# A change to a kernel

A Trainium2 kernel in raw Bass. Each change is traced through the code before it is run; then its result is given, and at the end why.

## The inputs

From the reference program:

~~~python
D_MODEL = 1024
BATCH = 1
SEQ = 256
DEPTH = 2
N_MEM = 256
N_MIXERS = 2
N_CONV_LAYERS = (DEPTH + 1) // 2
N_NSA_LAYERS = DEPTH // 2
CONV_WIDTH = 3
NSA_HEADS = 16
NSA_HEAD_DIM = D_MODEL // NSA_HEADS
NSA_KV_GROUPS = 4
NSA_HPG = NSA_HEADS // NSA_KV_GROUPS
CMP_BLOCK = 32
CMP_STRIDE = 16
CMP_HIDDEN = 2 * NSA_HEAD_DIM
SEL_BLOCK = 64
SEL_TOPK = 16
SEL_FORCE = 1.0e4
WINDOW = 512
Q_BLOCK = 128
XATTN_HEADS = 4
XATTN_HEAD_DIM = 128
XATTN_WIDTH = XATTN_HEADS * XATTN_HEAD_DIM
MIX_WIDTH = D_MODEL + XATTN_WIDTH
CONV_IN_WIDTH = 3 * D_MODEL + XATTN_WIDTH
NSA_IN_WIDTH = (NSA_HEADS * NSA_HEAD_DIM + 6 * NSA_KV_GROUPS * NSA_HEAD_DIM
                + 3 * NSA_HEADS + XATTN_WIDTH)
FFN_HIDDEN = ((8 * D_MODEL + 3 * 256 - 1) // (3 * 256)) * 256
REL_BUCKETS = 32
REL_MAX_DIST = 128
RMS_EPS = 1e-6
NEG = -1e30
kernel_name = "hybrid_shortconv_nsa_interleaved"
_drawn_inputs = setup_inputs
def setup_inputs(seed: int = 0) -> dict:
    key = jax.random.key(seed)
    ks = jax.random.split(key, 24)
    nrm = lambda k, shape, fan_in: jax.random.normal(k, shape, jnp.float32) * (fan_in ** -0.5)
    gain = lambda k, shape: 1.0 + 0.1 * jax.random.normal(k, shape, jnp.float32)
    return {
        "x": jax.random.normal(ks[0], (BATCH, SEQ, D_MODEL), jnp.float32),
        "mem": jax.random.normal(ks[1], (BATCH, N_MEM, D_MODEL), jnp.float32),
        "norm_mix_g": gain(ks[2], (DEPTH, D_MODEL)),
        "norm_mem_g": gain(ks[3], (DEPTH, D_MODEL)),
        "norm_ffn_g": gain(ks[4], (DEPTH, D_MODEL)),
        "norm_final_g": gain(ks[5], (D_MODEL,)),
        "w_in_conv": nrm(ks[6], (N_CONV_LAYERS, D_MODEL, CONV_IN_WIDTH), D_MODEL),
        "conv_w": nrm(ks[7], (N_CONV_LAYERS, CONV_WIDTH, D_MODEL), CONV_WIDTH),
        "w_in_nsa": nrm(ks[8], (N_NSA_LAYERS, D_MODEL, NSA_IN_WIDTH), D_MODEL),
        "cmp_pos_k": 0.1 * jax.random.normal(ks[9], (N_NSA_LAYERS, CMP_BLOCK, NSA_HEAD_DIM), jnp.float32),
        "cmp_w1_k": nrm(ks[10], (N_NSA_LAYERS, CMP_BLOCK * NSA_HEAD_DIM, CMP_HIDDEN), CMP_BLOCK * NSA_HEAD_DIM),
        "cmp_w2_k": nrm(ks[11], (N_NSA_LAYERS, CMP_HIDDEN, NSA_HEAD_DIM), CMP_HIDDEN),
        "cmp_pos_v": 0.1 * jax.random.normal(ks[12], (N_NSA_LAYERS, CMP_BLOCK, NSA_HEAD_DIM), jnp.float32),
        "cmp_w1_v": nrm(ks[13], (N_NSA_LAYERS, CMP_BLOCK * NSA_HEAD_DIM, CMP_HIDDEN), CMP_BLOCK * NSA_HEAD_DIM),
        "cmp_w2_v": nrm(ks[14], (N_NSA_LAYERS, CMP_HIDDEN, NSA_HEAD_DIM), CMP_HIDDEN),
        "rel_bias": 0.5 * jax.random.normal(ks[15], (REL_BUCKETS, NSA_HEADS), jnp.float32),
        "w_mem_kv": nrm(ks[16], (DEPTH, D_MODEL, 2 * XATTN_WIDTH), D_MODEL),
        "w_out": nrm(ks[17], (DEPTH, MIX_WIDTH, D_MODEL), MIX_WIDTH),
        "w_ffn_in": nrm(ks[18], (DEPTH, D_MODEL, 2 * FFN_HIDDEN), D_MODEL),
        "w_ffn_out": nrm(ks[19], (DEPTH, FFN_HIDDEN, D_MODEL), FFN_HIDDEN),
    }
def setup_inputs(seed=0):
    import zlib
    import numpy as np
    out = dict(_drawn_inputs(seed))
    spreads = {}
    factors = {'norm_mem_g': 5.544,
     'cmp_pos_k': 64.0,
     'cmp_pos_v': 3.762,
     'cmp_w1_k': 4.014,
     'cmp_w2_k': 3.787,
     'rel_bias': 2.959}
    for name, (base, spread) in spreads.items():
        noise = np.random.default_rng([zlib.crc32(name.encode()), seed]).standard_normal(out[name].shape)
        drawn = base * np.exp(spread * noise) if base else spread * noise
        out[name] = __import__('jax').numpy.asarray(drawn.astype(out[name].dtype))
    for name, factor in factors.items():
        out[name] = (out[name] * factor).astype(out[name].dtype)
    return out
~~~

## The kernel

This version passes the check below. Parts that the changes do not touch are left out, as marked.

~~~python
from contextlib import ExitStack
import numpy as np
import concourse.bass as bass
from concourse import mybir
ALU = mybir.AluOpType
ACT = mybir.ActivationFunctionType
AX_X = mybir.AxisListType.X
F32 = mybir.dt.float32
F32R = mybir.dt.float32r
P = 128
D, S, M = 1024, 256, 256
KT = D // P
TT = S // P
XH = 4
H, G, HPG, DK = 16, 4, 4, 64
MIXT = (D + XH * P) // P
FT = 2816 // P
CB, CS = 32, 16
NC = (S - CB) // CS + 1
BUCKETS = 32
CHUNK = 8 * P
RING = 6
RAW = RING // 2
AHEAD = 5
# ... lines 25 to 31 stand in the diff
PARTS = [("mem_k0", 4), ("mem_v0", 4), ("xq0", 4), ("conv", 3 * KT), ("out0", MIXT), ("ffn0", 3 * FT),
         ("mem_k1", 4), ("mem_v1", 4), ("cmp_k", 2), ("kq0", 3), ("w1_k", 2), ("cmp_v", 2), ("q0", 3), ("w1_v", 2),
         ("gates", 1), ("nat_v", 4), ("kq1", 6), ("xq1", 4), ("out1", MIXT), ("ffn1", 3 * FT)]
START, TOTAL = {}, 0
for _name, _count in PARTS:
    START[_name] = TOTAL
    TOTAL += _count
COUNT = dict(PARTS)
MEM_UNITS = [("mem", a, t) for a in range(XH) for t in range(TT)]
NSA_UNITS = [[("nsa", g, t, a) for t in range(TT) for a in range(HPG)] for g in range(G)]
UNITS = MEM_UNITS + NSA_UNITS[0] + NSA_UNITS[1] + MEM_UNITS + NSA_UNITS[2] + NSA_UNITS[3]
FIRST_UNIT = [0, len(MEM_UNITS), len(UNITS)]
# ... lines 44 to 54 left out
    first, end = FIRST_UNIT[layer], FIRST_UNIT[layer + 1]
# ... lines 56 to 66 left out
def build(nc, stream, xT, memT, gains, conv_w, cmp_pos, cmp_w2, rel_bias, dist_fwd, ident, outT):
    table_dram = nc.dram_tensor("bias_by_distance", (H, 2 * S), F32, kind="Internal").ap()
    with ExitStack() as ctx:
        def sb(name, shape, dt=F32):
            return ctx.enter_context(nc.sbuf_tensor(name, shape, dt))
        def sem(name):
            return ctx.enter_context(nc.semaphore(name))
# ... lines 74 to 77 left out
        mem = sb("mem", [P, KT, M])
        n_hi = sb("n_hi", [P, KT, S], F32R)
        n_lo = sb("n_lo", [P, KT, S], F32R)
        mix_hi = sb("mix_hi", [P, MIXT, S], F32R)
        mix_lo = sb("mix_lo", [P, MIXT, S], F32R)
        m_hi, m_lo = mix_hi[:, 0:KT], mix_lo[:, 0:KT]
        sq_sum = sb("sq_sum", [P, 2, S])
# ... lines 85 to 90 stand in the diff
        ones = sb("ones", [P, P])
        idt = sb("idt", [P, P])
        eps = sb("eps", [P, 1])
        tab = sb("tab", [BUCKETS + 1, H])
        bias = sb("bias", [P, H, S])
        bias_c = sb("bias_c", [P, TT, H, NC])
        pos = sb("pos", [P, 2, CS])
        w2 = sb("w2", [P, 2, P])
        xq = sb("xq", [P, XH, S])
        mk = sb("mk", [P, XH, M])
        mv = sb("mv", [P, 2, XH * P])
        silu = sb("silu", [P, 2, S])
        hid = sb("hid", [P, 2, S])
        hid_hi = sb("hid_hi", [P, 2, S], F32R)
        hid_lo = sb("hid_lo", [P, 2, S], F32R)
        sq = [silu, hid]
# ... lines 107 to 117 left out
        vc = sb("vc", [P, G, HPG * DK])
        lc = sb("lc", [P, H, NC])
        pc = sb("pc", [P, H, 32])
# ... lines 121 to 124 left out
        fwd = att[0:BUCKETS + 1, 1].rearrange("p b s -> p (b s)")
# ... lines 126 to 130 left out
        colc = sb("colc", [P, 4, H])
        bank = [ctx.enter_context(nc.psum_tensor(f"bank{i}", [P, 512], F32)) for i in range(8)]
        raw_loaded = [sem(f"raw_loaded{i}") for i in range(RAW)]
# ... lines 134 to 141 stand in the diff
        table_copied = sem("table_copied")
        table_stored = sem("table_stored")
# ... lines 144 to 147 left out
        NORMS = ["mem0", "x0", "f0", "mem1", "x1", "f1", "end"]
        sq_ready = sem("sq_ready")
        sq_added = sem("sq_added")
        sum_ready = sem("sum_ready")
        rms_ready = sem("rms_ready")
# ... lines 153 to 164 stand in the diff
        hid_lo_ready = sem("hid_lo_ready")
        blocks_ready = sem("blocks_ready")
# ... lines 167 to 187 left out
        out_hi = sem("out_hi")
        out_lo = sem("out_lo")
# ... lines 190 to 195 stand in the diff
            return bank[2 + odd]
        def tile_target(part, j):
# ... lines 198 to 201 left out
            pair = int(part[-1])
            return (ks[:, j, pair], 1.0) if j < 2 else (q_sb[:, 4 * pair + j - 2], SCALE)
# ... lines 204 to 219 stand in the diff
                    sp.wait_ge(lo_ready, i * RAW + (slot + 1 - RAW))
                    load(i * RAW + slot, slot)
            for c in range(full * RAW, TOTAL):
                sp.wait_ge(lo_ready, c - RAW + 1)
                load(c, c % RAW)
            for m in range(KT):
                sp.wait_ge(out_ready, m + 1)
                sp.dma_start(outT[:, m], mem[:, m]).then_inc(out_stored, 16)
# ... lines 228 to 258 stand in the diff
            def split_hi(c, slot, landed, may_wait=True):
                act.wait_ge(raw_loaded[slot % RAW], landed)
                if may_wait:
                    act.wait_ge(chunk_done, c - RING + 1)
                nc.scalar.copy(w_hi[:, slot], raw[:, slot % RAW]).then_inc(hi_ready, 1)
            def split_to(end):
                while split[0] < min(end, TOTAL):
                    c = split[0]
                    split_hi(c, c % RING, 16 * (c // RAW + 1), c >= RING)
                    split[0] += 1
            def split_loop(i, k, count):
                for _ in range(count):
                    c = split[0] + k[0]
                    split_hi(i * RING + c, c % RING, i * (16 * RING // RAW) + 16 * (c // RAW + 1))
                    k[0] += 1
            tiles = [0]
            def copy_tile(c, out, scale=1.0):
                act.wait_ge(chunk_done, c + 1)
                nc.scalar.mul(out, bank[tiles[0] % 2][:, 0:S], scale).then_inc(tile_copied, 1)
                tiles[0] += 1
            def copy_tiles(part, targets):
# ... lines 280 to 320 stand in the diff
                if u[0] == "mem":
                    nc.scalar.activation(att[:, k, 0], b[:, 0:M], ACT.Exp, bias=col[:, k, 0, 0:1],
# ... lines 323 to 355 left out
            def attention(layer):
                chunk = START["out0"] if layer == 0 else START["kq1"]
                for n, beside in steps_of(layer):
# ... lines 359 to 365 left out
                    for what, *which in beside:
# ... lines 367 to 369 left out
                            act.wait_ge(lc_ready, which[0] + 1)
                            nc.scalar.activation(lc[:], lc[:], ACT.Exp).then_inc(lc_exp, 1)
# ... lines 372 to 407 stand in the diff
                k = [0]
                for j in (0, 1):
                    split_loop(i, k, 2)
                    act.wait_ge(chunk_done, i * RING + (START["conv"] + 3 * j + 2))
# ... lines 412 to 414 left out
                    nc.scalar.copy(mix_hi[:, bass.ds(i * 2 + j, 1)], conv[:, j:j + 1]).then_inc(tok_hi, 1)
            split[0] += 3 * KT
# ... lines 417 to 429 stand in the diff
                nc.scalar.copy(r_hi[:], r_raw[:]).then_inc(blocks_hi, 1)
                copy_tiles(tiles_part, [tile_target(tiles_part, j) for j in range(3)])
                split_to(START[w1] + 2 + AHEAD)
                act.wait_ge(chunk_done, START[w1] + 2)
                nc.scalar.activation(hmid[:, kv], bank[2][:, 0:G * NC], ACT.Silu).then_inc(hmid_ready, 1)
            split_to(START["gates"] + 1 + AHEAD)
            act.wait_ge(chunk_done, START["gates"] + 1)
            nc.scalar.activation(gate[:].rearrange("p t b h -> p (t b h)"), bank[6][:, 0:TT * 3 * H],
                                 ACT.Exp, scale=-1.0).then_inc(gate_exp, 1)
# ... lines 439 to 449 stand in the diff
            steps = [0]
            def link(ins):
                steps[0] += 1
                ins.then_inc(dve_step, 1)
                dve.wait_ge(dve_step, steps[0])
# ... lines 455 to 458 left out
            def split_to(end):
                while split[0] < min(end, TOTAL):
                    split_lo(split[0], split[0] % RING)
                    split[0] += 1
            def split_loop(i, k, count):
                for _ in range(count):
# ... lines 465 to 506 stand in the diff
                if u[0] == "mem":
                    if n >= 3:
                        dve.wait_ge(turned, n - 2)
                    nc.vector.reduce_max(col[:, k, 0, 0:1], b[:, 0:M], AX_X, negate=True).then_inc(max_ready, 1)
# ... lines 511 to 549 left out
            def compressed(pair):
# ... lines 551 to 557 left out
                for odd in range(2):
                    ins = nc.vector.tensor_tensor(lcs[:, :, odd], cmp_bank(odd)[:, 0:TT * HPG * NC].rearrange(
# ... lines 560 to 573 left out
            def attention(layer):
                chunk = START["out0"] if layer == 0 else START["kq1"]
                for n, beside in steps_of(layer):
# ... lines 577 to 585 left out
                    for what, *which in beside:
                        if what == "cmp_scores":
                            compressed(*which)
                        elif what == "cmp_turn":
                            pair = which[0]
                            dve.wait_ge(pcT_ready, pair + 1)
                            nc.vector.tensor_copy(pcT[:, 4 * pair:4 * pair + 4],
                                                  bank[2][:].rearrange("p (u q) -> p u q", q=P)).then_inc(pcT_copied, 1)
# ... lines 594 to 635 stand in the diff
            with dve.Fori(0, KT // 2) as i:
                k = [0]
                done = [0]
# ... lines 639 to 642 left out
                for j in (0, 1):
# ... lines 644 to 656 left out
                    nc.vector.tensor_tensor(mix_lo[:, bass.ds(ft, 1)], conv[:, j:j + 1], f32(mix_hi[:, bass.ds(ft, 1)]),
                                            ALU.subtract).then_inc(tok_lo, 1)
                    dve.wait_ge(tok_lo, ft + 1)
                assert done[0] == per
            steps[0] += per * (KT // 2)
# ... lines 662 to 672 stand in the diff
                for pair in range(2):
                    dve.wait_ge(chunk_done, START[part] + pair + 1)
                    for gg in range(2):
                        for half in range(2):
                            src = bank[4 + pair][64 * gg:64 * gg + 64, CS * half:CS * (half + NC)]
                            at = slice(64 * half, 64 * half + 64)
                            ins = nc.vector.tensor_tensor(
# ... lines 680 to 692 left out
            nc.vector.tensor_copy(kc[:], bank[3][:, 0:G * NC].rearrange("p (g c) -> p g c", g=G))\
                .then_inc(kvc_copied, 1)
# ... lines 695 to 701 stand in the diff
                                      bank[3][0:NC, 0:G * DK].rearrange("p (g d) -> p g d", g=G))\
# ... lines 703 to 705 left out
            link(nc.vector.tensor_scalar(gate[:], gate[:], 1.0, None, ALU.add))
# ... lines 707 to 718 stand in the diff
            def three_passes(out, slot, cols, x_hi, x_lo, start, stop, **kw):
# ... lines 720 to 722 left out
            def project(c, slot, out, x_hi, x_lo, normed=None):
                pe.wait_ge(lo_ready, c + 1)
                for kt in range(KT):
                    if normed is not None:
                        pe.wait_ge(n_lo_ready, normed * KT + kt + 1)
                    ins = three_passes(out, slot, slice(kt * P, kt * P + P), x_hi[:, kt], x_lo[:, kt],
                                       kt == 0, kt == KT - 1)
                ins.then_inc(chunk_done, 1)
# ... lines 731 to 736 left out
            def project_tiles(part, x_hi, x_lo, normed=None):
                for n in range(COUNT[part]):
                    project_tile(START[part] + n, x_hi, x_lo, normed if n == 0 else None)
            def project_rows(part, x_hi, x_lo):
                pe.wait_ge(tile_copied, copied[0])
                for j in range(4):
                    c = START[part] + j
                    slot = c % RING
                    pe.wait_ge(lo_ready, c + 1)
                    for kt in (2 * j, 2 * j + 1):
                        cols = slice(kt % 2 * 512, kt % 2 * 512 + 512)
                        for t in range(TT):
                            at = slice(t * P, t * P + P)
                            nc.tensor.matmul(bank[t][:], x_hi[:, kt, at], w_hi[:, slot, cols], start=kt == 0, stop=False)
                            nc.tensor.matmul(bank[t][:], x_lo[:, kt, at], w_hi[:, slot, cols], start=False, stop=False)
                            ins = nc.tensor.matmul(bank[t][:], x_hi[:, kt, at], w_lo[:, slot, cols],
                                                   start=False, stop=kt == KT - 1)
                    ins.then_inc(chunk_done, 1)
                copied[0] += 2
# ... lines 756 to 774 stand in the diff
            def scores(n):
                u, b = UNITS[n], bank[4 + n % 2]
                if n >= 2:
                    pe.wait_ge(exp_ready if UNITS[n - 2][0] == "mem" else max_ready, n - 1)
# ... lines 779 to 888 left out
            def ffn(layer):
# ... lines 890 to 896 stand in the diff
                def down(f, parity, c, slot, first=False, last=False):
# ... lines 898 to 903 stand in the diff
                    for j in (0, 1):
                        c = base + 5 + 3 * j
                        gate_up(i * 2 + (2 + j), j, i * RING + c, c)
                        down(i * 2 + (1 + j), 1 - j, i * RING + (c + 2), c + 2)
                for f in (FT - 2, FT - 1):
                    c = base + 3 * f - 1
# ... lines 910 to 928 stand in the diff
                project(c, slot % RING, bank[j][:, 0:S], n_hi, n_lo)
# ... lines 930 to 935 stand in the diff
            with pe.Fori(1, KT // 2) as i:
                for j in (0, 1):
# ... lines 938 to 951 stand in the diff
                    project(c, c % RING, bank[4 + pair][:, 0:S], n_hi, n_lo, None if pair else normed)
            def hidden(kv, part):
                pe.wait_ge(blocks_lo, kv + 1)
                for j in range(2):
                    c = START[part] + j
                    pe.wait_ge(lo_ready, c + 1)
                    for l in range(8):
                        ll = 8 * j + l
                        ins = three_passes(bank[2][:, 0:G * NC], c % RING, slice(l * P, l * P + P),
                                           r_hi[:, ll].rearrange("p g c -> p (g c)"),
                                           r_lo[:, ll].rearrange("p g c -> p (g c)"), ll == 0, ll == CS - 1)
                    ins.then_inc(chunk_done, 1)
# ... lines 964 to 988 left out
            project_rows("nat_v", n_hi, n_lo)
            pe.wait_ge(tile_copied, copied[0])
# ... lines 991 to 997 stand in the diff
    def tiles(w):
# ... lines 999 to 1014 left out
    def ffn(i):
        w = tiles(x["w_ffn_in"][i])
        gate, up, out = w[:FT], w[FT:], by_input(x["w_ffn_out"][i])
        parts = [gate[0], up[0]]
        for f in range(1, FT):
            parts += [gate[f], up[f], out[f - 1]]
        return np.stack(parts + [out[FT - 1]])
# ... lines 1022 to 1024 left out
        "xq0": tiles(conv[:, 3 * D:]), "xq1": tiles(nsa[:, -XH * P:]),
# ... lines 1026 to 1036 left out
    for name, count in PARTS:
# ... lines 1038 to 1040 left out
    gains = np.stack([x["norm_mem_g"][0], x["norm_mix_g"][0], x["norm_ffn_g"][0],
                      x["norm_mem_g"][1], x["norm_mix_g"][1], x["norm_ffn_g"][1], x["norm_final_g"]])
# ... lines 1043 to 1072 left out
~~~

## The check

Each version is built for the chip and then run in the instruction-level simulator with its race detector on. The run must end, and the outputs must be finite and agree with the reference within bounds. A version can fail by a data race, a semaphore race, a deadlock, NaN or inf, wrong values, a read of memory that it has not written, or a refusal by the build. The simulator fills memory that was never written with NaN and refuses most reads of bytes that still belong to an earlier tile.

## Change 1, to the kernel above

~~~diff
--- before.py
+++ after.py
@@ -25,7 +25,8 @@
 EPS = 1e-6
 NEG = -1e30
 FFN_LOOPS = (FT - 4) // 2
-SMALL = 16 * 7
+CONSTS = 7
+SMALL = 16 * 6
 XSCALE = float(P) ** -0.5
 SCALE = float(DK) ** -0.5
 DIST0 = S
@@ -85,6 +86,7 @@
         rms = sb("rms", [P, S])
         rstd = sb("rstd", [P, S])
         mem_rstd = sb("mem_rstd", [P, M])
+        mem_rcol = sb("mem_rcol", [P, TT])
         normed = sb("normed", [P, 2, S])
         gain = sb("gain", [P, 7, KT])
         taps = sb("taps", [P, 3, KT])
@@ -134,8 +136,9 @@
         hi_ready = sem("hi_ready")
         lo_ready = sem("lo_ready")
         chunk_done = sem("chunk_done")
+        gain_loaded = sem("gain_loaded")
         x_loaded = sem("x_loaded")
-        mem_loaded = sem("mem_loaded")
+        mem_loaded = [sem(f"mem_loaded{i}") for i in range(2)]
         small_loaded = sem("small_loaded")
         consts_set = sem("consts_set")
         table_ready = sem("table_ready")
@@ -153,12 +156,18 @@
         normed_ready = sem("normed_ready")
         n_hi_ready = sem("n_hi_ready")
         n_lo_ready = sem("n_lo_ready")
+        bank_done = sem("bank_done")
         residual_added = sem("residual_added")
+        rcol_ready = sem("rcol_ready")
+        rcol_copied = sem("rcol_copied")
+        mk_copied = sem("mk_copied")
         tile_copied = sem("tile_copied")
         c_copied = sem("c_copied")
         tok_ready = sem("tok_ready")
         tok_hi = sem("tok_hi")
         tok_lo = sem("tok_lo")
+        gate_scaled = sem("gate_scaled")
+        up_scaled = sem("up_scaled")
         silu_ready = sem("silu_ready")
         hid_ready = sem("hid_ready")
         hid_hi_ready = sem("hid_hi_ready")
@@ -190,6 +199,7 @@
         def f32(ap):
             return ap.bitcast(F32)
         SUMMED = ["mem0", "x0", "f0", "x1", "f1", "end"]
+        ADDS = KT // 2
         def norm_source(name):
             return mem if name.startswith("mem") else h
         def cmp_bank(odd):
@@ -204,16 +214,16 @@
         block = ctx.enter_context(nc.Block())
         @block.sync
         def _(sp):
-            sp.dma_start(mem[:], memT).then_inc(mem_loaded, 16)
-            sp.dma_start(gain[:], gains).then_inc(small_loaded, 16)
-            sp.dma_start(h[:], xT).then_inc(x_loaded, 16)
+            sp.dma_start(gain[:], gains).then_inc(gain_loaded, 16)
+            for i in range(2):
+                half = slice(i * KT // 2, (i + 1) * KT // 2)
+                sp.dma_start(mem[:, half], memT[:, half]).then_inc(mem_loaded[i], 16)
             def load(c, slot):
                 sp.dma_start(raw[:, slot], stream[c]).then_inc(raw_loaded[slot], 16)
-            for tile, src in ((taps, conv_w), (idt, ident), (pos, cmp_pos), (w2, cmp_w2), (fwd, dist_fwd)):
-                sp.dma_start(tile if tile is fwd else tile[:], src).then_inc(small_loaded, 16)
-            sp.dma_start(tab[0:BUCKETS, :], rel_bias).then_inc(small_loaded, 16)
             for c in range(RAW):
                 load(c, c)
+                if c == 1:
+                    sp.dma_start(h[:], xT).then_inc(x_loaded, 16)
             full = TOTAL // RAW
             with sp.Fori(1, full) as i:
                 for slot in range(RAW):
@@ -228,31 +238,21 @@
             sp.wait_ge(out_stored, 16 * KT)
         @block.gpsimd
         def _(pool):
+            pool.dma_start(tab[0:BUCKETS, :], rel_bias).then_inc(small_loaded, 16)
+            for tile, src in ((fwd, dist_fwd), (idt[:], ident), (taps[:], conv_w), (pos[:], cmp_pos), (w2[:], cmp_w2)):
+                pool.dma_start(tile, src).then_inc(small_loaded, 16)
             for n, (tile, value) in enumerate(((ones, 1.0), (eps, EPS), (vpad, 0.0),
-                                               (tab[BUCKETS:BUCKETS + 1, :], NEG), (pc, 0.0), (vc, 0.0))):
+                                               (bias_c, NEG), (tab[BUCKETS:BUCKETS + 1, :], NEG), (pc, 0.0),
+                                               (vc, 0.0))):
                 if n:
                     pool.wait_ge(consts_set, n)
                 nc.gpsimd.memset(tile if tile.shape[0] == 1 else tile[:], value).then_inc(consts_set, 1)
-            def sum_of_squares(k):
-                for m in range(1, KT // 2):
-                    n = k * (KT // 2) + m
-                    pool.wait_ge(sq_ready, n + 1)
-                    if m == 1 and k:
-                        pool.wait_ge(sum_ready, k)
-                    first = sq[0] if m == 1 else sq_sum
-                    if m > 1:
-                        pool.wait_ge(sq_added, n - 1 - k)
-                    nc.gpsimd.tensor_tensor(sq_sum[:], first[:], sq[m % 2][:], ALU.add).then_inc(sq_added, 1)
-            sum_of_squares(0)
-            sum_of_squares(1)
             pool.wait_ge(table_copied, 1)
             pool.dma_start(table_dram, tab_row).then_inc(table_stored, 16)
             pool.wait_ge(table_stored, 16)
             rows = bass.AP(tensor=table_dram.tensor, offset=DIST0 - (P - 1), ap=[[1, P], [2 * S, H], [1, S]])
             pool.dma_start(bias[:], rows).then_inc(bias_loaded, 16)
             pool.wait_ge(bias_loaded, 16)
-            for k in range(2, len(SUMMED)):
-                sum_of_squares(k)
         @block.scalar
         def _(act):
             split = [0]
@@ -280,41 +280,48 @@
                 for n, target in enumerate(targets):
                     split_to(START[part] + n + 1 + AHEAD)
                     copy_tile(START[part] + n, *target)
-            def copy_rows(part, outs):
+            def copy_rows(part, outs, factors=(1.0, 1.0)):
                 split_to(START[part] + 4 + AHEAD)
                 act.wait_ge(chunk_done, START[part] + 4)
                 for t, out in enumerate(outs):
-                    nc.scalar.copy(out, bank[t][:]).then_inc(tile_copied, 1)
+                    nc.scalar.mul(out, bank[t][:], factors[t]).then_inc(tile_copied, 1)
             squares = [0]
-            hi_norms = [0]
+            his = [0]
+            normed_tiles = [0]
+            def gained(name):
+                src, hi = (mem, m_hi) if name.startswith("mem") else (h, n_hi)
+                act.wait_ge(gain_loaded, 16)
+                for m in range(KT):
+                    if name == "mem0":
+                        act.wait_ge(mem_loaded[m // (KT // 2)], 16)
+                    elif name != "mem1":
+                        act.wait_ge(residual_added, KT // 2 * (SUMMED.index(name) - 2) + m // 2 + 1)
+                    nc.scalar.mul(hi[:, m], src[:, m], gain[:, NORMS.index(name), m:m + 1]).then_inc(n_hi_ready, 1)
+                    his[0] += 1
             def square(name):
                 src, k = norm_source(name), SUMMED.index(name)
-                if True:
-                    for m in range(KT // 2):
-                        n = squares[0]
-                        if name == "mem0":
-                            act.wait_ge(mem_loaded, 16)
-                        elif name == "x0":
-                            act.wait_ge(x_loaded, 16)
-                        else:
-                            act.wait_ge(residual_added, KT // 2 * (k - 2) + m + 1)
-                        if n >= 2:
-                            act.wait_ge(sq_added, 3 * k + max(0, m - 2) if m < 2 else 3 * k + m - 1)
-                        nc.scalar.activation(sq[n % 2][:], src[:, 2 * m:2 * m + 2], ACT.Square).then_inc(sq_ready, 1)
-                        squares[0] += 1
-            def norm(name):
-                if name in SUMMED:
-                    act.wait_ge(sum_ready, SUMMED.index(name) + 1)
-                    act.wait_ge(consts_set, 6)
-                    nc.scalar.activation(rms[:], bank[7][:, 0:S], ACT.Sqrt, bias=eps[:, 0:1],
-                                         scale=1.0 / D).then_inc(rms_ready, 1)
-                if name == "end":
-                    return
-                hi = m_hi if name.startswith("mem") else n_hi
+                for m in range(KT // 2):
+                    if name == "mem0":
+                        act.wait_ge(mem_loaded[1], 16)
+                    elif name == "x0":
+                        act.wait_ge(x_loaded, 16)
+                    else:
+                        act.wait_ge(residual_added, KT // 2 * (k - 2) + m + 1)
+                    if m >= 2:
+                        act.wait_ge(sq_added, ADDS * k + 1)
+                    elif k:
+                        act.wait_ge(sq_added, ADDS * (k - 1) + 2 + m)
+                    nc.scalar.activation(sq[m % 2][:], src[:, 2 * m:2 * m + 2], ACT.Square).then_inc(sq_ready, 1)
+            def root(name):
+                act.wait_ge(sum_ready, SUMMED.index(name) + 1)
+                act.wait_ge(consts_set, CONSTS)
+                nc.scalar.activation(rms[:], bank[7][:, 0:S], ACT.Sqrt, bias=eps[:, 0:1],
+                                     scale=1.0 / D).then_inc(rms_ready, 1)
+            def norm_hi():
                 for m in range(KT):
-                    act.wait_ge(normed_ready, hi_norms[0] + 1)
-                    nc.scalar.copy(hi[:, m], normed[:, hi_norms[0] % 2]).then_inc(n_hi_ready, 1)
-                    hi_norms[0] += 1
+                    act.wait_ge(normed_ready, normed_tiles[0] + 1)
+                    nc.scalar.copy(n_hi[:, m], normed[:, normed_tiles[0] % 2]).then_inc(n_hi_ready, 1)
+                    normed_tiles[0] += 1
             def exp(n):
                 u, k, b = UNITS[n], n % 3, bank[4 + n % 2]
                 act.wait_ge(max_ready, n + 1)
@@ -372,36 +379,54 @@
                         chunk += what in ("tile", "out")
             def ffn(layer):
                 base = START[f"ffn{layer}"]
-                def tile(f, parity, done):
-                    count = f + (layer * FT + 1)
-                    act.wait_ge(chunk_done, done)
-                    nc.scalar.activation(silu[:, parity], bank[4 + parity][:, 0:S], ACT.Silu).then_inc(silu_ready, 1)
-                    act.wait_ge(hid_ready, count)
+                def gate_silu(f, parity):
+                    act.wait_ge(gate_scaled, f + (layer * FT + 1))
+                    nc.scalar.activation(silu[:, parity], silu[:, parity], ACT.Silu).then_inc(silu_ready, 1)
+                def hidden_hi(f, parity):
+                    act.wait_ge(hid_ready, f + (layer * FT + 1))
                     nc.scalar.copy(hid_hi[:, parity], hid[:, parity]).then_inc(hid_hi_ready, 1)
+                gained(f"f{layer}")
+                square(f"f{layer}")
+                split_to(base + 1 + AHEAD)
+                root(f"f{layer}")
                 split_to(base + 2 + AHEAD)
-                tile(0, 0, base + 2)
+                gate_silu(0, 0)
+                hidden_hi(0, 0)
                 split_to(base + 4 + AHEAD)
-                tile(1, 1, base + 4)
+                gate_silu(1, 1)
+                hidden_hi(1, 1)
                 if layer == 0:
-                    norm("mem1")
+                    gained("mem1")
                 split_to(base + 5 + AHEAD)
                 with act.Fori(0, FFN_LOOPS) as i:
                     k = [0]
                     for j in (0, 1):
-                        split_loop(i, k, 2)
-                        tile(i * 2 + (2 + j), j, i * RING + (base + 5 + 3 * j + 2))
+                        split_loop(i, k, 1)
+                        gate_silu(i * 2 + (2 + j), j)
+                        split_loop(i, k, 1)
+                        hidden_hi(i * 2 + (2 + j), j)
                         split_loop(i, k, 1)
                 split[0] += FFN_LOOPS * RING
                 for f in (FT - 2, FT - 1):
                     split_to(base + 3 * f + 1 + AHEAD)
-                    tile(f, f % 2, base + 3 * f + 1)
+                    gate_silu(f, f % 2)
+                    hidden_hi(f, f % 2)
+            gained("mem0")
+            split_to(1)
             square("mem0")
-            norm("mem0")
+            split_to(3)
+            square("x0")
             split_to(AHEAD)
-            square("x0")
-            norm("x0")
-            copy_tiles("mem_k0", [(mk[:, n], 1.0) for n in range(XH)])
-            copy_rows("mem_v0", [mv[:, t] for t in range(2)])
+            root("mem0")
+            split_to(START["mem_v0"] + AHEAD)
+            root("x0")
+            norm_hi()
+            split_to(START["xq0"] + AHEAD)
+            act.wait_ge(rcol_ready, 1)
+            nc.scalar.copy(mem_rcol[:], bank[6][:, 0:TT]).then_inc(rcol_copied, 1)
+            act.wait_ge(rcol_copied, 1)
+            mem_factors = [mem_rcol[:, t:t + 1] for t in range(TT)]
+            copy_rows("mem_v0", [mv[:, t] for t in range(2)], mem_factors)
             copy_tiles("xq0", [tile_target("xq0", n) for n in range(XH)])
             split_to(START["conv"] + AHEAD)
             with act.Fori(0, KT // 2) as i:
@@ -417,13 +442,12 @@
             act.wait_ge(table_stored, 16)
             attention(0)
             split_to(START["ffn0"] + AHEAD)
-            square("f0")
-            norm("f0")
             ffn(0)
             square("x1")
-            copy_tiles("mem_k1", [(mk[:, n], 1.0) for n in range(XH)])
-            norm("x1")
-            copy_rows("mem_v1", [mv[:, t] for t in range(2)])
+            split_to(START["mem_v1"] + AHEAD)
+            root("x1")
+            norm_hi()
+            copy_rows("mem_v1", [mv[:, t] for t in range(2)], mem_factors)
             for kv, (raws, w1, tiles_part) in enumerate((("cmp_k", "w1_k", "kq0"), ("cmp_v", "w1_v", "q0"))):
                 split_to(START[raws] + 2 + AHEAD)
                 act.wait_ge(blocks_ready, kv + 1)
@@ -439,11 +463,9 @@
             copy_rows("nat_v", [v_nat[:, t].rearrange("p b g d -> p (b g d)") for t in range(TT)])
             attention(1)
             split_to(START["ffn1"] + AHEAD)
-            square("f1")
-            norm("f1")
             ffn(1)
             square("end")
-            norm("end")
+            root("end")
         @block.vector
         def _(dve):
             split = [0]
@@ -465,42 +487,66 @@
                     c = split[0] + k[0]
                     split_lo(i * RING + c, c % RING)
                     k[0] += 1
-            norms = [0]
-            def add_residual(part):
-                dve.wait_ge(chunk_done, START[part] + dict(PARTS)[part])
-                for b in range(4):
-                    hh = h[:, 2 * b:2 * b + 2]
-                    nc.vector.tensor_tensor(hh, bank[b][:].rearrange("p (m s) -> p m s", m=2), hh, ALU.add)\
-                        .then_inc(residual_added, 1)
+            his = [0]
+            normed_tiles = [0]
+            residuals = [0]
+            def add_residual(part, b):
+                if b < 3:
+                    dve.wait_ge(bank_done, residuals[0] // 4 * 3 + b + 1)
+                else:
+                    dve.wait_ge(chunk_done, START[part] + COUNT[part])
+                hh = h[:, 2 * b:2 * b + 2]
+                nc.vector.tensor_tensor(hh, bank[b][:].rearrange("p (m s) -> p m s", m=2), hh, ALU.add)\
+                    .then_inc(residual_added, 1)
+                residuals[0] += 1
+            def gained_lo(name, m):
+                src, hi, lo = (mem, m_hi, m_lo) if name.startswith("mem") else (h, n_hi, n_lo)
+                dve.wait_ge(gain_loaded, 16)
+                if name != "mem0" and name != "mem1":
+                    dve.wait_ge(residual_added, KT // 2 * (SUMMED.index(name) - 2) + m // 2 + 1)
+                dve.wait_ge(n_hi_ready, his[0] + 1)
+                nc.vector.scalar_tensor_tensor(out=lo[:, m], in0=src[:, m],
+                                               scalar=gain[:, NORMS.index(name), m:m + 1], in1=f32(hi[:, m]),
+                                               op0=ALU.mult, op1=ALU.subtract).then_inc(n_lo_ready, 1)
+                his[0] += 1
+            def add_squares(name):
+                k = SUMMED.index(name)
+                dve.wait_ge(sq_ready, KT // 2 * k + 2)
+                if k:
+                    dve.wait_ge(sum_ready, k)
+                nc.vector.tensor_tensor(sq_sum[:], sq[0][:], sq[1][:], ALU.add).then_inc(sq_added, 1)
+                for m in (2, 3):
+                    dve.wait_ge(sq_ready, KT // 2 * k + m + 1)
+                    dve.wait_ge(sq_added, ADDS * k + m - 1)
+                    nc.vector.tensor_tensor(sq_sum[:], sq_sum[:], sq[m % 2][:], ALU.add).then_inc(sq_added, 1)
+                dve.wait_ge(sq_added, ADDS * k + 3)
+                nc.vector.tensor_tensor(sq_sum[:, 0], sq_sum[:, 0], sq_sum[:, 1], ALU.add).then_inc(sq_added, 1)
+            def inverse(name):
+                dve.wait_ge(rms_ready, SUMMED.index(name) + 1)
+                link(nc.vector.reciprocal((mem_rstd if name == "mem0" else rstd)[:], rms[:]))
             def norm(name):
-                src = norm_source(name)
-                if name in SUMMED:
-                    dve.wait_ge(rms_ready, SUMMED.index(name) + 1)
-                    dst = mem_rstd if name == "mem0" else rstd
-                    link(nc.vector.reciprocal(dst[:], rms[:]))
-                r = mem_rstd if name.startswith("mem") else rstd
                 gcol = NORMS.index(name)
-                lo, hi = (m_lo, m_hi) if name.startswith("mem") else (n_lo, n_hi)
                 def low(m, n):
-                    dve.wait_ge(n_hi_ready, n + 1)
-                    nc.vector.tensor_tensor(lo[:, m], normed[:, n % 2], f32(hi[:, m]), ALU.subtract)\
+                    dve.wait_ge(n_hi_ready, his[0] + 1)
+                    nc.vector.tensor_tensor(n_lo[:, m], normed[:, n % 2], f32(n_hi[:, m]), ALU.subtract)\
                         .then_inc(n_lo_ready, 1)
-                if name == "mem0":
-                    dve.wait_ge(small_loaded, SMALL)
-                    dve.wait_ge(consts_set, 6)
+                    his[0] += 1
                 for m in range(KT):
-                    n = norms[0]
+                    n = normed_tiles[0]
                     out, done = (mem[:, m], out_ready) if name == "end" else (normed[:, n % 2], normed_ready)
                     if name != "end" and n >= 2:
-                        dve.wait_ge(n_lo_ready, n - 1)
-                    nc.vector.scalar_tensor_tensor(out=out, in0=src[:, m],
-                                                   scalar=gain[:, gcol, m:m + 1], in1=r[:],
+                        dve.wait_ge(n_lo_ready, his[0])
+                    nc.vector.scalar_tensor_tensor(out=out, in0=h[:, m], scalar=gain[:, gcol, m:m + 1], in1=rstd[:],
                                                    op0=ALU.mult, op1=ALU.mult).then_inc(done, 1)
                     if name != "end" and m >= 1:
                         low(m - 1, n - 1)
-                    norms[0] += 1
+                    normed_tiles[0] += 1
                 if name != "end":
-                    low(KT - 1, norms[0] - 1)
+                    low(KT - 1, normed_tiles[0] - 1)
+            def memory_keys(part, pair):
+                dve.wait_ge(chunk_done, START[part] + 2 * pair + 2)
+                nc.vector.tensor_tensor(mk[:, 2 * pair:2 * pair + 2], bank[4 + pair][:].rearrange("p (a m) -> p a m", a=2),
+                                        mem_rstd[:, None].to_broadcast([P, 2, M]), ALU.mult).then_inc(mk_copied, 1)
             def largest(n):
                 u, k, b = UNITS[n], n % 3, bank[4 + n % 2]
                 dve.wait_ge(scores_ready, n + 1)
@@ -594,42 +640,77 @@
                         chunk += what in ("tile", "out")
             def ffn(layer):
                 base = START[f"ffn{layer}"]
-                def tile(f, parity):
+                def scale_gate_up(f, parity, done):
+                    dve.wait_ge(chunk_done, done)
+                    if not (layer == 0 and isinstance(f, int) and f < 2):
+                        dve.wait_ge(hid_lo_ready, f + (layer * FT - 1))
+                    nc.vector.tensor_tensor(silu[:, parity], bank[4 + parity][:, 0:S], rstd[:], ALU.mult)\
+                        .then_inc(gate_scaled, 1)
+                    nc.vector.tensor_tensor(hid[:, parity], bank[4 + parity][:, S:2 * S], rstd[:], ALU.mult)\
+                        .then_inc(up_scaled, 1)
+                def hidden(f, parity):
                     count = f + (layer * FT + 1)
+                    dve.wait_ge(up_scaled, count)
                     dve.wait_ge(silu_ready, count)
-                    if not (layer == 0 and isinstance(f, int) and f < 2):
-                        dve.wait_ge(hid_lo_ready, count - 2)
-                    nc.vector.tensor_tensor(hid[:, parity], bank[4 + parity][:, S:2 * S], silu[:, parity], ALU.mult)\
+                    nc.vector.tensor_tensor(hid[:, parity], hid[:, parity], silu[:, parity], ALU.mult)\
                         .then_inc(hid_ready, 1)
-                    dve.wait_ge(hid_hi_ready, count)
+                def hidden_lo(f, parity):
+                    dve.wait_ge(hid_hi_ready, f + (layer * FT + 1))
                     nc.vector.tensor_tensor(hid_lo[:, parity], hid[:, parity], f32(hid_hi[:, parity]), ALU.subtract)\
                         .then_inc(hid_lo_ready, 1)
-                split_to(base + 2 + AHEAD)
-                tile(0, 0)
-                split_to(base + 4 + AHEAD)
-                tile(1, 1)
+                name, part = f"f{layer}", f"out{layer}"
+                add_residual(part, 0)
+                for b in range(4):
+                    if b < 3:
+                        add_residual(part, b + 1)
+                    gained_lo(name, 2 * b)
+                    gained_lo(name, 2 * b + 1)
+                add_squares(name)
+                split_to(base + 1 + AHEAD)
+                inverse(name)
+                for f in (0, 1):
+                    scale_gate_up(f, f, base + 2 + 2 * f)
+                    split_to(base + 2 + 2 * f + AHEAD)
+                    hidden(f, f)
+                    hidden_lo(f, f)
                 if layer == 0:
-                    norm("mem1")
+                    for m in range(KT):
+                        gained_lo("mem1", m)
                 split_to(base + 5 + AHEAD)
                 with dve.Fori(0, FFN_LOOPS) as i:
                     k = [0]
                     for j in (0, 1):
-                        split_loop(i, k, 2)
-                        tile(i * 2 + (2 + j), j)
+                        f = i * 2 + (2 + j)
                         split_loop(i, k, 1)
+                        scale_gate_up(f, j, i * RING + (base + 5 + 3 * j + 2))
+                        split_loop(i, k, 1)
+                        hidden(f, j)
+                        split_loop(i, k, 1)
+                        hidden_lo(f, j)
                 split[0] += FFN_LOOPS * RING
                 for f in (FT - 2, FT - 1):
+                    scale_gate_up(f, f % 2, base + 3 * f + 1)
                     split_to(base + 3 * f + 1 + AHEAD)
-                    tile(f, f % 2)
-            norm("mem0")
-            split_to(AHEAD)
-            norm("x0")
-            split_to(START["mem_k0"] + 4 + AHEAD)
+                    hidden(f, f % 2)
+                    hidden_lo(f, f % 2)
+                for b in range(4):
+                    add_residual(f"ffn{layer}", b)
+                add_squares("x1" if layer == 0 else "end")
             dve.wait_ge(table_ready, 1)
             nc.vector.tensor_copy(tab_row, bank[2][0:H, :]).then_inc(table_copied, 1)
-            nc.vector.tensor_copy(bias_c[:].rearrange("p t h c -> p t c h"),
-                                  bank[3][:, 0:TT * NC * H].rearrange("p (t c h) -> p t c h", t=TT, c=NC))\
-                .then_inc(table_copied, 1)
+            for m in range(KT):
+                gained_lo("mem0", m)
+            split_to(1)
+            add_squares("mem0")
+            split_to(3)
+            add_squares("x0")
+            split_to(AHEAD)
+            inverse("mem0")
+            memory_keys("mem_k0", 0)
+            split_to(START["mem_v0"] + AHEAD)
+            memory_keys("mem_k0", 1)
+            inverse("x0")
+            norm("x0")
             split_to(START["conv"] + AHEAD)
             per = 2 * 4
             conv_steps = steps[0]
@@ -662,11 +743,11 @@
             split[0] += 3 * KT
             attention(0)
             split_to(START["ffn0"] + AHEAD)
-            add_residual("out0")
-            norm("f0")
             ffn(0)
-            add_residual("ffn0")
             split_to(START["mem_v1"] + AHEAD)
+            memory_keys("mem_k1", 0)
+            memory_keys("mem_k1", 1)
+            inverse("x1")
             norm("x1")
             split_to(START["cmp_k"] + AHEAD)
             def blocks(kv, part):
@@ -695,7 +776,7 @@
             dve.wait_ge(chunk_done, START["w1_k"] + 2)
             blocks_low(1)
             split_to(START["gates"] + AHEAD)
-            dve.wait_ge(consts_set, 6)
+            dve.wait_ge(consts_set, CONSTS)
             dve.wait_ge(kvc_ready, 2)
             for a in range(HPG):
                 nc.vector.tensor_copy(vc[32 * a:32 * a + NC, :, a * DK:(a + 1) * DK],
@@ -707,12 +788,18 @@
             link(nc.vector.reciprocal(gate[:], gate[:]))
             split_to(START["nat_v"] + COUNT["nat_v"] + AHEAD)
             dve.wait_ge(bias_loaded, 16)
+            dve.wait_ge(consts_set, CONSTS)
+            for t in range(TT):
+                last = (t + 1) * P - CB
+                blocks_seen = min(NC, last // CS + 1)
+                stop = last - blocks_seen * CS
+                ins = nc.vector.tensor_copy(bias_c[:, t, :, 0:blocks_seen],
+                                            bias[:, :, last:(None if stop < 0 else stop):-CS])
+            link(ins)
             attention(1)
             split_to(START["ffn1"] + AHEAD)
-            add_residual("out1")
-            norm("f1")
             ffn(1)
-            add_residual("ffn1")
+            inverse("end")
             norm("end")
         @block.tensor
         def _(pe):
@@ -756,19 +843,19 @@
             squares = [0]
             def sum_squares():
                 k = squares[0]
-                pe.wait_ge(sq_added, 3 * (k + 1))
+                pe.wait_ge(sq_added, ADDS * (k + 1))
                 if k:
                     pe.wait_ge(rms_ready, k)
                     pe.wait_ge(out_lo, outputs_before(FIRST_UNIT[(k - 1) // 2]))
-                for m in range(2):
-                    ins = nc.tensor.matmul(bank[7][:, 0:S], ones[:], sq_sum[:, m], start=m == 0, stop=m == 1)
-                ins.then_inc(sum_ready, 1)
+                nc.tensor.matmul(bank[7][:, 0:S], ones[:], sq_sum[:, 0], start=True, stop=True).then_inc(sum_ready, 1)
                 squares[0] += 1
             def accumulate(c, slot, x_hi, x_lo, first, last):
                 pe.wait_ge(lo_ready, c + 1)
                 for m in range(KT):
                     ins = three_passes(bank[m // 2][:, m % 2 * S:m % 2 * S + S], slot, slice(m * P, m * P + P),
                                        x_hi, x_lo, first and m % 2 == 0, last, skip_group_check=True)
+                    if last and m % 2 and m < KT - 1:
+                        ins.then_inc(bank_done, 1)
                 ins.then_inc(chunk_done, 1)
             def query(g, a, t):
                 return q_sb[64 * (g % 2):64 * (g % 2) + 64, 4 * (g // 2) + a, t * P:t * P + P]
@@ -890,7 +977,7 @@
                 base = START[f"ffn{layer}"]
                 def gate_up(f, parity, c, slot, normed=None):
                     if not (layer == 0 and isinstance(f, int) and f < 2):
-                        pe.wait_ge(hid_ready, f + (layer * FT - 1))
+                        pe.wait_ge(up_scaled, f + (layer * FT - 1))
                     for j in range(2):
                         project(c + j, (slot + j) % RING, bank[4 + parity][:, j * S:j * S + S], n_hi, n_lo,
                                 normed if j == 0 else None)
@@ -898,6 +985,7 @@
                     pe.wait_ge(hid_lo_ready, f + (layer * FT + 1))
                     accumulate(c, slot % RING, hid_hi[:, parity], hid_lo[:, parity], first, last)
                 gate_up(0, 0, base, base, NORMS.index(f"f{layer}"))
+                sum_squares()
                 gate_up(1, 1, base + 2, base + 2)
                 down(0, 0, base + 4, base + 4, first=True)
                 with pe.Fori(0, FFN_LOOPS) as i:
@@ -910,19 +998,23 @@
                     gate_up(f, f % 2, c, c)
                     down(f - 1, (f - 1) % 2, c + 2, c + 2)
                 down(FT - 1, (FT - 1) % 2, base + 3 * FT - 1, base + 3 * FT - 1, last=True)
-            pe.wait_ge(consts_set, 6)
+            def memory_keys(part, pair, normed=None):
+                for a in range(2):
+                    c = START[part] + 2 * pair + a
+                    project(c, c % RING, bank[4 + pair][:, a * M:a * M + M], m_hi, m_lo, None if a else normed)
+            pe.wait_ge(small_loaded, SMALL)
+            pe.wait_ge(consts_set, CONSTS)
+            nc.tensor.matmul(bank[2][0:H, :], tab[:], fwd, start=True, stop=True).then_inc(table_ready, 1)
+            memory_keys("mem_k0", 0, NORMS.index("mem0"))
             sum_squares()
+            memory_keys("mem_k0", 1)
             sum_squares()
-            project_tiles("mem_k0", m_hi, m_lo, normed=0)
-            pe.wait_ge(small_loaded, SMALL)
-            nc.tensor.matmul(bank[2][0:H, :], tab[:], fwd, start=True, stop=True)
+            project_rows("mem_v0", m_hi, m_lo)
+            pe.wait_ge(mk_copied, 1)
             for t in range(TT):
-                for j in range(NC):
-                    at = DIST0 + t * P - (CB - 1) - CS * j
-                    ins = nc.tensor.matmul(bank[3][:, (t * NC + j) * H:(t * NC + j + 1) * H],
-                                           fwd[:, at:at + P], tab[:], start=True, stop=True)
-            ins.then_inc(table_ready, 1)
-            project_rows("mem_v0", m_hi, m_lo)
+                ins = nc.tensor.matmul(bank[6][:, t:t + 1], mem_rstd[:, t * P:t * P + P], idt[:, 0:1],
+                                       start=True, stop=True)
+            ins.then_inc(rcol_ready, 1)
             pe.wait_ge(n_lo_ready, 2 * KT)
             project_tiles("xq0", n_hi, n_lo)
             def conv_tile(j, c, slot):
@@ -930,6 +1022,7 @@
                 project(c + 1, (slot + 1) % RING, bank[j][:, S:2 * S], n_hi, n_lo)
                 project(c + 2, (slot + 2) % RING, bank[4 + j][:, 0:S], n_hi, n_lo)
             pe.wait_ge(tile_copied, copied[0])
+            pe.wait_ge(mk_copied, 2)
             base = START["conv"]
             for j in (0, 1):
                 conv_tile(j, base + 3 * j, base + 3 * j)
@@ -938,14 +1031,16 @@
                     pe.wait_ge(tok_ready, i * 2 + (j - 1))
                     conv_tile(j, i * RING + (base + 3 * j), base + 3 * j)
             pe.wait_ge(tok_ready, KT)
-            pe.wait_ge(table_copied, 2)
+            pe.wait_ge(table_copied, 1)
             attention(0)
+            ffn(0)
+            pe.wait_ge(up_scaled, FT)
+            memory_keys("mem_k1", 0)
+            memory_keys("mem_k1", 1)
             sum_squares()
-            ffn(0)
             pe.wait_ge(residual_added, KT)
-            project_tiles("mem_k1", m_hi, m_lo)
-            sum_squares()
             project_rows("mem_v1", m_hi, m_lo)
+            pe.wait_ge(mk_copied, 4)
             def raw_blocks(part, normed=None):
                 for pair in range(2):
                     c = START[part] + pair
@@ -991,7 +1086,6 @@
             pe.wait_ge(gate_exp, 1)
             pe.wait_ge(blocks_ready, 2)
             attention(1)
-            sum_squares()
             ffn(1)
             sum_squares()
 def layout(x):
~~~

### Trace

1. The diff in order.
- Constants: `SMALL` 112→96, `CONSTS = 7`. New SBUF `mem_rcol` [P,2].
- New semaphores `gain_loaded`, `mem_loaded[2]`, `bank_done`, `rcol_*`, `mk_copied`, `gate_scaled`, `up_scaled`; `ADDS = 4`.
- SP loads gain, two halves of `mem`, raw chunks and `h`. Pool takes six small loads and a `bias_c` memset, and loses its square sums.
- ACT: `gained` writes hi = src·gain without the rms, `square`/`root` are split, `gate_silu` works in place on `silu`, `copy_rows` takes factors.
- DVE: `gained_lo`, `add_squares`, `inverse`, `memory_keys` (banks 4, 5 to `mk`), per-bank residual adds, rstd scaling in the FFN, `bias_c` built from `bias`.
- PE: one ones-matmul per sum, `bank_done`, keys in banks 4 and 5, `rcol` in bank 6, `sum_squares` after the first `gate_up`.

2. Small loads. Pool issues tab, fwd, idt, taps, pos and w2, six times 16 = 96 = `SMALL`. DVE lost its own `small_loaded` wait, yet reads `taps` and `pos`. DVE first waits `table_ready` 1, and PE issues that matmul after `small_loaded` 96 and `consts_set` 7. The order is carried. `gain` has its own wait on both engines. The memsets number 7: ones, eps, vpad, bias_c, tab row, pc, vc.

3. Square ring. `sq_added` rises by 4 per norm: first add, m=2, m=3, final fold. For x0 (k=1), ACT m=0 waits 4·0+2 = 2, the last read of `sq[0]`; m=1 waits 3, the last read of `sq[1]`; m=2,3 wait 5, the first add of x0. DVE's first x0 add waits `sum_ready` 1 before rewriting `sq_sum`. PE waits 4(k+1). The counts fit. For f0 (k=2) ACT waits 6 and 7.

4. Can the start deadlock? ACT splits chunk 0, squares mem0, splits to 3, and then squares x0, where m=2 needs `sq_added` 5, hence `sum_ready` 1, hence PE's chunks 0 and 1. DVE does `split_to(1)`, mem0 adds, `split_to(3)`, so `lo_ready` reaches 3 before its x0 adds. PE proceeds. Next `split_to(9)` on ACT: chunk 8 waits `chunk_done` 3 and a load gated by `lo_ready` 6. DVE reaches chunk 5 after `inverse("mem0")` and `memory_keys(…,0)`, which need only `root("mem0")` and `chunk_done` 2. ACT issues that root earlier. PE's chunks 4–7 need `lo_ready` 8, given by DVE's split to 9. No cycle.

5. Does `root("x0")` overwrite `rms` while `inverse("mem0")` reads it? `sum_ready` 2 does not depend on that reciprocal. But ACT's split of chunk 8 waits for a load issued after `lo_ready` 6, the split of chunk 5, which DVE issues after the linked reciprocal. Later roots are separated by a whole layer part. Ordered.

6. Memory keys. Bank 4 holds two groups of 256 columns, and the second `first_mm` comes after the first group has finished; the Trainium skill's PSUM page says it clears bits, not data. DVE multiplies one PSUM input by a broadcast `mem_rstd`, which is legal. `mk_copied` 2 precedes conv's use of banks 4 and 5, and 4 precedes `raw_blocks`. Before mem_k1, `up_scaled` 22 shows the last FFN readings of those banks done; it also follows `gained_lo("mem1")` on DVE. The Trainium skill's VectorE page says the next op starts only once the pipe has emptied, so those earlier writes are down by then.

7. Values. `mem_rstd[:, t*P…]` as stationary times `idt[:,0:1]` gives row 0 of mem_rstd per token, the same on all partitions owing to the ones matmul. PE waits `mk_copied` 1, after the linked reciprocal. ACT waits `rcol_ready`, then `rcol_copied`, and only then uses the scale. Layer 1 reuses it for the same mem. Tokens lie on partitions in mv, so the factor fits.

8. hi/lo counting. Both engines produce mem0, x0, f0, mem1, x1, f1, eight each, agreeing with `NORMS` indices 0–5. `gained("mem1")` overwrites `m_hi` after `gate_silu(1)`, which lies behind all of out0. For f0, `n_hi` is rewritten after `residual_added` 1, hence after out0's last pass began finishing banks; every earlier PE reader of `n_hi` precedes it.

9. Residuals. `bank_done` fires at m=1, 3, 5 of a last accumulate, three per part; DVE waits residuals//4·3+b+1: 1,2,3, then 4,5,6. Bank 3 uses `chunk_done`. `residual_added` targets: f0 1–4, x1 5–8, f1 9–12, end 13–16. Right. The new `down(0)` waits `hid_lo_ready`, which DVE issues after the residual reads.

10. FFN. f0: PE `gate_up(0)`, `sum_squares`, `gate_up(1)`. ACT's chunk base+5 needs `chunk_done` base; base+6 needs base+1; root then follows. No loop. Middle trip i=0, j=0: f=2, DVE waits `chunk_done` base+7, PE needs `up_scaled` 1; splits base+10 to base+12 wait base+5 to base+7. Tail f=21 waits base+64. Buffers: `scale_gate_up` waits `hid_lo_ready` f−1, which covers f−2's ACT and DVE reads; PE's reuse of bank 4+parity waits `up_scaled`, after the gate read. Layer 1, f=0 waits 21. `square("x1")` on `silu`/`hid` waits `residual_added` 5, after the last hidden values are used.

11. `bias_c`. `bias[p,h,s]` holds distance p+s−127; block j of tile t needs s = (t+1)·128−32−16j. t=0: 96 down to 0, 7 values, `blocks_seen` 7, stop −16 becomes None. t=1: 224 to 0, 15 values. For the rest, t=0 and j≥7, the distance is at most −16, so the NEG memset is the right value. DVE waits `bias_loaded` 16 and `consts_set` 7 first, and links the last copy. The negative step stays inside `bias`; whether the builder's slicing takes it is the open point. The SBUF page reports a backwards VectorE step measured on the chip.

12. Bank counting. Keys leave `project_tile` and `copy_tiles` together, four each, so bank parity holds at xq0 and kq0. `project_rows` for mem_v1 is kept behind `residual_added` 8. Bank 6's `rcol` is read before the `tile_copied` that PE awaits ahead of conv.

13. The riskiest orderings are the reuse of `rms` in step 5, closed by the raw ring's `lo_ready` wait, and the reversed slice, whose indices come out right. No fault was found on the printed lines, so a pass is forecast, with the slice and unseen aliases as the remaining doubt.

Verdict before the run: it passes the check (chance of passing: 80 in 100).

### Result

The version passed the check.

## Why change 1 passed

A near version failed with a semaphore race:

~~~text
SemaphoreRace: Activation (I-143) waits for semaphore $108 mem_loaded >= 16, which can be met by SP (I-53) (incremented it to 16) and also by SP (I-54) (incremented it to 32): on hardware the wait may pass after either.
~~~

From that version to this one:

~~~diff
--- before.py
+++ after.py
@@ -139,5 +139,5 @@
         gain_loaded = sem("gain_loaded")
         x_loaded = sem("x_loaded")
-        mem_loaded = sem("mem_loaded")
+        mem_loaded = [sem(f"mem_loaded{i}") for i in range(2)]
         small_loaded = sem("small_loaded")
         consts_set = sem("consts_set")
@@ -216,6 +216,7 @@
         def _(sp):
             sp.dma_start(gain[:], gains).then_inc(gain_loaded, 16)
-            for half in (slice(0, KT // 2), slice(KT // 2, KT)):
-                sp.dma_start(mem[:, half], memT[:, half]).then_inc(mem_loaded, 16)
+            for i in range(2):
+                half = slice(i * KT // 2, (i + 1) * KT // 2)
+                sp.dma_start(mem[:, half], memT[:, half]).then_inc(mem_loaded[i], 16)
             def load(c, slot):
                 sp.dma_start(raw[:, slot], stream[c]).then_inc(raw_loaded[slot], 16)
@@ -293,5 +294,5 @@
                 for m in range(KT):
                     if name == "mem0":
-                        act.wait_ge(mem_loaded, 16 * (m // (KT // 2) + 1))
+                        act.wait_ge(mem_loaded[m // (KT // 2)], 16)
                     elif name != "mem1":
                         act.wait_ge(residual_added, KT // 2 * (SUMMED.index(name) - 2) + m // 2 + 1)
@@ -302,5 +303,5 @@
                 for m in range(KT // 2):
                     if name == "mem0":
-                        act.wait_ge(mem_loaded, 32)
+                        act.wait_ge(mem_loaded[1], 16)
                     elif name == "x0":
                         act.wait_ge(x_loaded, 16)
@@ -535,5 +536,5 @@
                     out, done = (mem[:, m], out_ready) if name == "end" else (normed[:, n % 2], normed_ready)
                     if name != "end" and n >= 2:
-                        dve.wait_ge(n_lo_ready, his[0] - (m > 1) + (m == 0) * 0)
+                        dve.wait_ge(n_lo_ready, his[0])
                     nc.vector.scalar_tensor_tensor(out=out, in0=h[:, m], scalar=gain[:, gcol, m:m + 1], in1=rstd[:],
                                                    op0=ALU.mult, op1=ALU.mult).then_inc(done, 1)
~~~

The near version broke at the split load of `mem`. Two SP DMAs write its halves, and ACT's `gained("mem0")` must know which half has landed.

In the passing version each half has its own semaphore: `.then_inc(mem_loaded[i], 16)`, awaited by `act.wait_ge(mem_loaded[m // (KT // 2)], 16)`. Tiles 0 to 3 wait on the first, 4 to 7 on the second. `square("mem0")` waits only `mem_loaded[1]`, but it follows `gained("mem0")` on ACT, which already waited for both halves. DVE's `gained_lo("mem0", m)` waits for `gain_loaded` but not for `mem_loaded`; `n_hi_ready` orders it behind ACT.

The near version put both DMAs on one `mem_loaded`, and ACT waited `16 * (m // (KT // 2) + 1)`, which is 16 for the first half. The message names that wait, I-143, and says both I-53 (to 16) and I-54 (to 32) can meet it. The last hunk of the diff only raises DVE's `n_lo_ready` wait in `norm` by one for m > 1; the message does not concern it.

The deciding rule is in the message: a wait must not be one that an increment it did not count can help to meet, when that increment is ordered neither after the wait nor after the increments that the wait counted. The Trainium skill's DMA page supports it for the chip: with two DMAs in flight on one semaphore, the later one's early engine completions can fill the count, so each in-flight slot needs its own semaphore. That failure on hardware was not run here.

The trace in hindsight. The forecast was right, though no step tests the semaphore the near version broke: step 1 only lists `mem_loaded[2]`.

False words: step 10, "base+6 needs base+1; root then follows". `split_to(base + 1 + AHEAD)` ends with chunk base+5, so `root` precedes chunk base+6. Step 10's label "Middle trip i=0" is only loose: it is the first of the loop's 9 trips, and its counts are right.

Step 6 infers from the pipe emptying that earlier DVE writes "are down by then"; the VectorE page says that gap is not a data-visibility fence, so the support is weak.

Steps 3, 9 and 11 recount correctly. The pass settles step 11's reversed slice for the builder. Step 13's unseen aliases rested on left-out lines.

To carry over. When one load is split into several DMAs in flight, check that each part has its own semaphore or that nothing waits for an intermediate count of a shared one; also follow readers without a load wait back to an instruction that had it.
